# A change to a kernel

A Trainium2 kernel in raw Bass. Each change is traced through the code before it is run; then its result is given, and at the end why.

## The inputs

From the reference program:

~~~python
D_MODEL = 2048
BATCH = 1
SEQ = 512
DEPTH = 1
DEC_BATCH = 8
DEC_SEQ = 1
PAST_LEN = 2048
PAGE_SIZE = 128
N_HEADS = 16
N_KV_HEADS = 2
HEAD_DIM = 64
GROUP = N_HEADS // N_KV_HEADS
ATTN_WIDTH = N_HEADS * HEAD_DIM
KV_WIDTH = N_KV_HEADS * HEAD_DIM
WINDOW = 128
BLOCK = WINDOW
ROPE_THETA = 10000.0
CONV_WIDTH = D_MODEL // 2
CONV_K = 3
D_FF = 5632
PLE_DIM = 256
RMS_EPS = 1e-6
IN_COLS = ATTN_WIDTH + 2 * KV_WIDTH + 3 * CONV_WIDTH + 2 * D_MODEL
kernel_name = "hybrid_swa_sink_shortconv_convffn_step"
_drawn_inputs = setup_inputs
def setup_inputs(seed: int = 0) -> dict:
    key = jax.random.key(seed)
    ks = jax.random.split(key, 26)
    f32 = jnp.float32
    def nrm(k, shape, scale=1.0):
        return jax.random.normal(k, shape, f32) * scale
    def gain(k):
        return 1.0 + 0.05 * jax.random.normal(k, (DEPTH, D_MODEL), f32)
    return {
        "x_prompt": nrm(ks[0], (BATCH, SEQ, D_MODEL)),
        "x_sample": nrm(ks[1], (DEC_BATCH, DEC_SEQ, D_MODEL)),
        "state_attn_k": nrm(ks[2], (DEPTH, DEC_BATCH, WINDOW, N_KV_HEADS, HEAD_DIM)),
        "state_attn_v": nrm(ks[3], (DEPTH, DEC_BATCH, WINDOW, N_KV_HEADS, HEAD_DIM)),
        "state_conv": nrm(ks[4], (DEPTH, DEC_BATCH, CONV_K - 1, CONV_WIDTH)),
        "state_ffn_conv": nrm(ks[5], (DEPTH, DEC_BATCH, CONV_K - 1, D_FF)),
        "p_prompt": nrm(ks[6], (DEPTH, BATCH, SEQ, PLE_DIM)),
        "p_sample": nrm(ks[7], (DEPTH, DEC_BATCH, DEC_SEQ, PLE_DIM)),
        "norm_mix_pre": gain(ks[8]),
        "norm_mix_post": gain(ks[9]),
        "norm_ffn_pre": gain(ks[10]),
        "norm_ffn_post": gain(ks[11]),
        "w_in": nrm(ks[12], (DEPTH, D_MODEL, IN_COLS), D_MODEL ** -0.5),
        "attn_sinks": nrm(ks[13], (DEPTH, N_HEADS), 0.5),
        "conv_w": nrm(ks[14], (DEPTH, CONV_K, CONV_WIDTH), CONV_K ** -0.5),
        "w_attn_branch": nrm(ks[15], (DEPTH, ATTN_WIDTH, D_MODEL), ATTN_WIDTH ** -0.5),
        "w_conv_branch": nrm(ks[16], (DEPTH, CONV_WIDTH, D_MODEL), CONV_WIDTH ** -0.5),
        "b_gate": nrm(ks[17], (DEPTH, 2, D_MODEL), 0.02),
        "w_o": nrm(ks[18], (DEPTH, D_MODEL, D_MODEL), D_MODEL ** -0.5),
        "w_ffn_up": nrm(ks[19], (DEPTH, D_MODEL, 2 * D_FF), D_MODEL ** -0.5),
        "ffn_conv_w": nrm(ks[20], (DEPTH, CONV_K, D_FF), CONV_K ** -0.5),
        "ffn_conv_b": nrm(ks[21], (DEPTH, D_FF), 0.02),
        "w_ffn_down": nrm(ks[22], (DEPTH, D_FF, D_MODEL), D_FF ** -0.5),
        "w_ple": nrm(ks[23], (DEPTH, PLE_DIM, D_MODEL), PLE_DIM ** -0.5),
        "w_ple_gate": nrm(ks[24], (DEPTH, D_MODEL, D_MODEL), D_MODEL ** -0.5),
    }
def setup_inputs(seed=0):
    import zlib
    import numpy as np
    out = dict(_drawn_inputs(seed))
    spreads = {}
    factors = {'attn_sinks': 8.0, 'b_gate': 8.0, 'ffn_conv_b': 5.062}
    for name, (base, spread) in spreads.items():
        noise = np.random.default_rng([zlib.crc32(name.encode()), seed]).standard_normal(out[name].shape)
        drawn = base * np.exp(spread * noise) if base else spread * noise
        out[name] = __import__('jax').numpy.asarray(drawn.astype(out[name].dtype))
    for name, factor in factors.items():
        out[name] = (out[name] * factor).astype(out[name].dtype)
    return out
~~~

## The kernel

This version passes the check below. Parts that the changes do not touch are left out, as marked.

~~~python
from contextlib import ExitStack
import concourse.bass as bass
from concourse import mybir
import numpy as np
P = 128
D = 2048
KD = D // P
TP, TS = 512, 8
T = TP + TS
HALF = T // 2
HD, NH, NKV, GRP = 64, 16, 2, 8
KA = NH * HD // P
FF = 5632
KF = FF // P
# ... lines 15 to 20 left out
KH = 8
U_Q, U_CONV, U_SIG = 2, 6, 18
U_O, N_O = 32, KD // 2
U_UP = U_O + KD // 2
U_DOWN = U_UP + KF
DOWN_NK = (8, 8, 6)
U_GATE = U_DOWN + 8 * 3
U_END = U_GATE + KD // 2
SETS = ((0, U_O, 8), (U_O, 8, 8), (U_UP, KF, 8),
        (U_DOWN, 8, 8), (U_DOWN + 8, 8, 8), (U_DOWN + 16, 8, 6), (U_GATE, 8, 8))
NBR = 2 * KD
PLAIN = (0, U_UP, U_GATE)
# ... lines 33 to 60 left out
def build(nc, sstream, x_in, p_in, chan_in, sinkp_in, sinks_in, cstate_in, fstate_in,
# ... lines 62 to 65 left out
    with ExitStack() as ctx:
# ... lines 67 to 75 left out
        HB = KH * HALF * 4
        r_raw4 = region(4 * HB)
        r_op = region(10 * HB)
        r_w = region((8 + 1) * KH * P * 4 + 2 * 4 * 4 * P * 4)
# ... lines 80 to 86 left out
        s_raw = [[sub(f"s_raw{i}{q}", [P, KH * P]) for q in range(4)] for i in range(2)]
        s_one = sub("s_one", [P, KH * P])
# ... lines 89 to 91 left out
        raw4 = at("raw4", [P, 4, KH, HALF], r_raw4)
# ... lines 93 to 98 left out
        o_hi = [at(f"o_hi{j}", [P, KH, HALF], hi_at(j), f32r) for j in range(7)]
        slot_lo = {n: at(f"lo_{n}", [P, KH, HALF], slot_at[n], f32r) for n in SLOTS}
        slot_raw = {n: raw4[:, i, :, :] if i < 4 else at(f"raw_{n}", [P, KH, HALF], slot_at[n])
# ... lines 102 to 149 left out
        o[0] = o_w
        g_in = [sub(f"g_in{i}", [P, T]) for i in range(2)]
        ma_sb = sub("ma_sb", [P, T])
        assert o[0] <= r_g + KD * XB
        y_sb = at("y_sb", [P, KD, T], r_g)
        o[0] = r_g + 8 * XB
        fzb = [sub(f"fzb{i}", [P, T + 2]) for i in range(2)]
        fcv = sub("fcv", [P, T])
        ge = sub("ge", [P, T])
        g_half = [sub(f"g_half{i}", [P, HALF]) for i in range(2)]
        fo = [sub(f"fo{i}", [P, T]) for i in range(2)]
        assert o[0] <= r_g + KD * XB, (o[0] - r_g, KD * XB)
        o[0] = r_g
        d_sb = [sub(f"d_sb{i}", [P, 2, T]) for i in range(2)]
        pl_sb = [sub(f"pl_sb{i}", [P, 2, T]) for i in range(2)]
        xx_sb = [sub(f"xx_sb{i}", [P, 2, T]) for i in range(2)]
        assert o[0] <= r_g + KD * XB
        d_first = at("d_first", [P, 2, T], hi_at(6))
        pl_first = at("pl_first", [P, 2, T], hi_at(6) + 2 * XB)
        assert 4 * XB <= HB
        sq_h = at("sq_h", [P, 2, HALF], r_c)
        nv_s = at("nv_s", [P, T], r_c)
        o[0] = r_c
        ident = sub("ident", [P, P])
        rotm = sub("rotm", [P, P])
        sinkp = sub("sinkp", [P, NH])
        sinks = sub("sinks", [P, 1])
        cs_s = sub("cs_s", [P, KA, TS])
        o[0] = max(o[0], r_c + XB)
        chan = sub("chan", [P, NCHAN])
        ones = sub("ones", [P, P])
        rstd = sub("rstd", [P, T])
        sq_acc = at("sq_acc", [P, 2, HALF], o[0] - XB)
        fs_s = sub("fs_s", [P, KF, TS])
        ctail = sub("ctail", [P, KA, TS + 2])
        ftail = sub("ftail", [P, KF, TS + 2])
        small = sub("small", [P, 6, 8])
        table_out = sub("table_out", [P, 8])
        assert o[0] <= nc.sbuf_usable_end, (o[0], nc.sbuf_usable_end)
        def scratch(name, shape):
            return nc.dram_tensor(name, shape, f32, kind="Internal").ap()
        q_scr = scratch("q_scr", [P, KA, T])
        a_scr = scratch("a_scr", [P, KA, T])
        b_scr = scratch("b_scr", [P, KA, T])
        g_scr = scratch("g_scr", [KD, P, 2, T])
        x_scr = scratch("x_scr", [P, KD, T])
        x2_scr = scratch("x2_scr", [P, KD, T])
        ple_scr = scratch("ple_scr", [P, KD, T])
        f_scr = scratch("f_scr", [2, P, KF, HALF])
        pair = [ctx.enter_context(nc.psum_tensor(f"pair{i}", [P, 2, 512], f32)) for i in range(4)]
        bank = [pair[2][:, 0, :], pair[2][:, 1, :], pair[3][:, 0, :], pair[3][:, 1, :]]
        def both(i):
            return pair[i][:, :, 0:HALF]
        def two(ap):
            return ap.rearrange("p (h t) -> p h t", h=2)
        def set_of(u):
            return max(s for s, (u0, _, _) in enumerate(SETS) if u >= u0)
        def is_first(u):
            return u == SETS[set_of(u)][0]
        def is_last(u):
            return u == U_END - 1 or is_first(u + 1)
        def nk_of(u):
            return SETS[set_of(u)][2]
        def is_second(u):
# ... lines 214 to 231 stand in the diff
        BR_S = len(SPLIT)
        SPLIT += [("br", m, h) for m in range(NBR) for h in range(2)]
        SPLIT += split_of(range(U_O, U_UP))
        PLE_S = len(SPLIT)
        SPLIT += [("ple", i, 0) for i in range(NPH)]
        SPLIT += split_of(range(U_UP, U_END))
        place = {x: n for n, x in enumerate(SPLIT)}
        def s_of(u, j, h=0):
            return place[u, j, h]
        def used_by(n):
            u, j, h = SPLIT[n]
            if u == "br":
                return BR_H + 2 * j + h
            return PLE_H + j if u == "ple" else h_of(u, j, h)
        def split_src(n):
            u, j, h = SPLIT[n]
            if u == "br":
                r, q = R_BR + j // 4, j % 4
                return r, q, s_raw[r % 2][q][:, h * 4 * P:(h + 1) * 4 * P]
            if u == "ple":
                r, q = R_PLE, j // 2
                return r, q, s_raw[r % 2][q][:, (j % 2) * 4 * P:(j % 2 + 1) * 4 * P]
            return r_of(u), {0: 0, 3: 1, 6: 3}.get(j), w_src(u, j, h)
        def w_src(u, j, h):
            raw = s_raw[r_of(u) % 2]
            src = (raw[0], s_one, raw[0], raw[1], raw[2], raw[1], raw[3])[j]
            n = nk_of(u) // 2 * P
            return src[:, h * n:(h + 1) * n]
        def x_tile(k):
            return raw4[:, 0:2, k, :] if k < KH else raw4[:, 2:4, k - KH, :]
        HOLDS = [("11", "12", t2, "21", "4", b22, "6")
                 for t2, b22 in (("E", "A"), ("E", "A"), ("E", "A"), ("A", "E"), ("E", "A"),
                                 ("A", "E"), ("A", "E"))]
        def halves(s, h):
            kh = SETS[s][2] // 2
            return slice(h * kh, (h + 1) * kh)
        def raw_of(s, j):
            if s == S_GATE and j in (0, 3, 5):
                k0, half = {0: (0, 0), 3: (KH, 0), 5: (KH, 1)}[j]
                return y_sb[:, k0:k0 + KH, half * HALF:(half + 1) * HALF]
            return slot_raw[HOLDS[s][j]]
        def b12_of(s):
            return y_sb[:, 0:KH, HALF:T] if s == S_GATE else slot_raw["12"]
        def lo_of(s, j):
            return slot_lo[HOLDS[s][j]]
        def slot_free(eng, s, j):
            if s == 1:
                eng.wait_ge(v_used, BR_H + 2 * NBR)
            elif s:
                before = HOLDS[s - 1].index(HOLDS[s][j])
                eng.wait_ge(v_used, h_of(SETS[s][0] - 1, before, 1) + 1)
        def sem(name):
            return ctx.enter_context(nc.semaphore(name))
        chan_ready = sem("chan_ready")
        tab_ready = sem("tab_ready")
        p_ready = sem("p_ready")
        X_PARTS = ((0, 1), (1, 2), (2, 4), (4, 6), (6, 8), (8, 10), (10, 12), (12, 14), (14, 16))
        x_part = [sem(f"x_part{i}") for i in range(len(X_PARTS))]
        kv_first = sem("kv_first")
        bias_half = sem("bias_half")
        sq_ready = sem("sq_ready")
        sq_added = sem("sq_added")
        x_rdy = sem("x_rdy")
        kv_used = sem("kv_used")
# ... lines 296 to 356 left out
        v_used = sem("v_used")
# ... lines 358 to 361 left out
        o_hi_rdy = sem("o_hi_rdy")
        o_rdy = sem("o_rdy")
# ... lines 364 to 399 left out
        def _(sp):
            def load(r, parts=(2, 0, 1, 3)):
                nk = DOWN_NK[2] if r_of(U_DOWN + 16) <= r < r_of(U_GATE) else KH
                for q in parts:
                    if r - 2 == 0:
                        sp.wait_ge(kv_used, (8, 16, 8, 16)[q])
                    elif R_BR <= r - 2 < R_BR + NBR // 4:
                        sp.wait_ge(v_lo_rdy, s_of("br", 4 * (r - 2 - R_BR) + q, 1) + 1)
                    elif r - 2 == R_PLE:
                        sp.wait_ge(v_lo_rdy, PLE_S + 2 * q + 2)
                    elif r >= 2:
                        w, j = unit_of(r - 2), (5, 5, 4, 6)[q]
                        if w in PLAIN:
                            sp.wait_ge(v_used, h_of(w, 0) + (6, 14, 6, 14)[q])
                        elif in_fp32(w, j):
                            sp.wait_ge(v_used, h_of(w, j, 1) + 1)
                        else:
                            sp.wait_ge(v_lo_rdy, s_of(w, j, 1) + 1)
                    sp.dma_start(s_raw[r % 2][q][:, 0:nk * P], sstream[r, q, :, 0:nk * P])\
                      .then_inc(s_rdy[r % 2][q], 16)
            def kv_piece(q, a, b, done):
                c = slice(a % KH * P, (a % KH + b - a) * P)
                sp.dma_start(s_raw[0][q][:, c], sstream[0, q, :, c]).then_inc(done, 16)
            for i, (a, b) in enumerate(X_PARTS):
                sp.dma_start(x_raw[:, a:b, :], x_in[:, a:b, :]).then_inc(x_part[i], 16)
                for q in (a // KH, 2 + a // KH):
                    if i == 0:
                        kv_piece(q, 0, 2, kv_first)
                    elif i > 1:
                        kv_piece(q, a, b, s_rdy[0][q] if b % KH == 0 else x_part[i])
# ... lines 430 to 439 left out
            def h_store(u):
# ... lines 441 to 445 left out
                elif kind(u) == "B":
# ... lines 447 to 490 left out
            def x_piece(u, dram, n, slot):
                name, upper, half = PIECES[n]
                product_done(u, HOLDS[set_of(u)].index(slot))
                sp.dma_start(slot_raw[slot], dram[:, upper * KH:(upper + 1) * KH,
# ... lines 495 to 569 left out
            def gate_in(i):
                if i == 0:
                    sp.wait_ge(v_used, h_of(U_GATE - 1, 6, 1) + 1)
                if i == 1:
                    sp.wait_ge(v_used, h_of(U_GATE + 1, 5, 1) + 1)
                    sp.wait_ge(o_rdy, 14 * S_GATE + 2 * low_order(S_GATE).index(5) + 2)
                    sp.wait_ge(t4_done, 2 * S_GATE + 2)
# ... lines 577 to 599 left out
            load(r_of(U_GATE) + 2)
# ... lines 601 to 603 left out
            for i in range(1, 8):
                u = U_GATE + i
# ... lines 606 to 616 left out
        def _(pe):
            def quarter_of(k):
                return s_raw[0][k // KH], s_raw[0][2 + k // KH], slice(k % KH * P, (k % KH + 1) * P)
            def x_half(k, h):
                return raw4[:, 2 * (k // KH) + h, k % KH, :]
# ... lines 622 to 630 left out
            for k in range(KD):
# ... lines 632 to 634 left out
                for n, w in enumerate(quarter_of(k)[:2]):
                    if k == 0:
                        pe.wait_ge(kv_first, 32)
                    if k % KH == KH - 2:
                        pe.wait_ge(s_rdy[0][2 * n + k // KH], 16)
# ... lines 640 to 747 left out
            def banks_free(s, u, j, parity):
# ... lines 749 to 763 left out
                if isinstance(u, int) and u - 1 in PLAIN and j in (0, 3):
                    pe.wait_ge(c11_out if j == 0 else c22_out, u)
            def plain_unit(s):
                u, _, nk = SETS[s]
# ... lines 768 to 771 left out
                for k in range(nk * 2):
                    pe.wait_ge((h_rdy, None, h2_rdy, None, None, None, xn_rdy)[s],
                               (KD if s == S_GATE else 0) + k + 1)
                    for n, outs in enumerate((((0, 1), (1, 1)), ((0, 0), (1, 0)))):
                        q = 2 * n + k // KH
                        if k % KH == 0:
                            pe.wait_ge(s_rdy[r % 2][q], 16 * (r // 2 + 1))
                        for h in range(2):
                            src = (y_sb[:, k, h * HALF:(h + 1) * HALF] if s == S_GATE
                                   else x_half(k, h))
                            a, b = outs[h]
                            mm = pe.matmul(pair[a][:, b, 0:HALF],
                                           s_raw[r % 2][q][:, k % KH * P:(k % KH + 1) * P], src,
# ... lines 785 to 787 left out
            def raw_product(s, u, j, parity):
                nk = SETS[s][2]
# ... lines 790 to 794 left out
                for h in range(2):
# ... lines 796 to 803 left out
                    elif 3 <= s <= 5:
                        pe.wait_ge(f_in[{0: 0, 3: 2, 5: 3}[j]], 16 * (s - 2))
                    w = w_src(u, j, h)
                    for kk in range(kh):
                        k = h * kh + kk
                        if s == 1 and is_first(u) and j in (0, 3, 5):
                            pe.wait_ge(merged_ready, (k if j == 0 else KH + k) + 1)
# ... lines 811 to 814 left out
            def first_unit(s):
                if SETS[s][0] in PLAIN:
                    plain_unit(s)
                    return
                mixed_unit(s, SETS[s][0], 0)
            def mixed_unit(s, u, parity):
                for j in range(7):
                    if in_fp32(u, j):
                        raw_product(s, u, j, parity)
                    else:
                        split_product(s, u, j, parity, lambda h: (s_of(u, j, h) + 1, s_of(u, j, h) % 4))
            def second_unit(s):
                mixed_unit(s, SETS[s][0] + 1, 1)
            def split_product(s, u, j, parity, weights):
                nk = SETS[s][2]
# ... lines 830 to 833 left out
                for h in range(2):
                    pe.wait_ge(o_rdy, 14 * s + 2 * low_order(s).index(j) + h + 1)
# ... lines 836 to 845 left out
            def unit(s, u, parity, also={}):
                u0 = SETS[s][0]
                late = s_of(u0 + 2, 0) - 14 * (u0 + 2)
# ... lines 849 to 856 left out
            def units(s):
                u0, n, _ = SETS[s]
# ... lines 859 to 895 left out
            def branch_step(m, p, n):
                if isinstance(m, int) and m == 0:
                    pe.wait_ge(m_ready, 16)
                elif isinstance(m, int) and m == 1:
# ... lines 900 to 946 left out
            for s in range(2, S_GATE + 1):
                if s == S_GATE:
# ... lines 949 to 954 left out
        def _(act):
# ... lines 956 to 965 left out
            for i, (a, b) in enumerate(X_PARTS):
                act.wait_ge(x_part[i], 16 if i < 2 or b % KH == 0 else 48)
# ... lines 968 to 971 left out
                        act.wait_ge(sq_added, max(k - 2, 1))
                    nc.scalar.activation(sq_a[k % 2][:, :], x_raw[:, k, :], ACT.Square)\
                      .then_inc(sq_ready, 1)
            warm(ACT.Sqrt, 0)
            root(0)
            bias = chan[:, C_BGATE:C_BGATE + 2 * KD]
            nc.scalar.activation(bias, bias, ACT.Copy, scale=0.5).then_inc(bias_half, 1)
            warm(ACT.Exp, 1)
            def v_high(n):
                if n >= len(SPLIT):
                    return
                if n >= 4:
                    act.wait_ge(v_used, used_by(n - 4) + 1)
                u, j, h = SPLIT[n]
                r, q, src = split_src(n)
                if q is None:
                    act.wait_ge({1: s1_done, 2: s2_done, 4: s3_done, 5: s4_done}[j], 2 * (u - earlier(u)) + h + 1)
                else:
                    act.wait_ge(s_rdy[r % 2][q], 16 * (r // 2 + 1))
                width = src.shape[1]
                nc.scalar.activation(v_hi[:, n % 4, 0:width], src, ACT.Copy,
                                     scale=0.5 if u == "br" else 1.0).then_inc(v_hi_rdy, 1)
            def o_high(s, j):
                u0 = SETS[s][0]
                if s == 1 and j <= 4:
                    act.wait_ge(v_used, BR_H + (NBR if j < 4 else 2 * NBR))
                elif s == 2 and j == 0:
                    act.wait_ge(v_used, PLE_H + NPH)
                elif s:
                    act.wait_ge(v_used, h_of(u0 - 1, j, 1) + 1)
                if s == 2 and 1 <= j <= 4:
                    act.wait_ge(ple_stored[j - 1], 16)
                if s == 2 and j == 5:
                    act.wait_ge(sum_ready, 3)
                if s == S_GATE and j == 6:
                    act.wait_ge(y_stored[0], 32)
                for h in range(2):
                    if j in (1, 2, 4, 6):
                        act.wait_ge({1: t1_done, 2: t2_done, 4: t3_done, 6: t4_done}[j], 2 * s + h + 1)
                    elif 3 <= s <= 5:
                        act.wait_ge(f_in[{0: 0, 3: 2, 5: 3}[j]], 16 * (s - 2))
                    else:
                        act.wait_ge((h_rdy, merged_ready, h2_rdy, None, None, None, xn_rdy)[s],
                                    (KD if s == S_GATE else 0) + (4 * h + 4 if j == 0 else KH + 4 * h + 4))
                    nc.scalar.activation(o_hi[j][:, halves(s, h), :], raw_of(s, j)[:, halves(s, h), :],
                                         ACT.Copy).then_inc(o_hi_rdy, 1)
            def copied(u, j, dst, done):
                act.wait_ge(v_used, h_of(u, j, 1) + 1)
                a, b = ((0, u % 2), (1, 1), (0, u % 2))[j]
                nc.scalar.activation(dst, pair[a][:, b, 0:HALF], ACT.Copy).then_inc(done, 1)
            def first_unit(s, evac):
                u = SETS[s][0]
                nxt = s_of(u, 5)
                o_high(s, 5)
                evac(u, 0)
                evac(u, 3)
                o_high(s, 6)
                evac(u, 5)
                v_high(nxt)
                v_high(nxt + 1)
                v_high(nxt + 2)
                v_high(nxt + 3)
                evac(u, 9)
                o_high(s, 3)
                evac(u, 11)
# ... lines 1037 to 1043 stand in the diff
                                          (d22, (1, 0), c22_out), (d21, (0, 0), c21_out)):
                    if dst is not None:
                        nc.scalar.activation(dst, pair[a][:, b, 0:HALF], ACT.Copy).then_inc(done, 1)
            def second_unit(s, evac):
                u = SETS[s][0] + 1
                nxt = s_of(u + 1, 0)
# ... lines 1050 to 1061 stand in the diff
                v_high(now + 1)
                for i in range(14):
                    evac(u, i)
                    if i in (0, 1, 2):
                        o_high(s, (1, 2, 4)[i])
                    if i == 4:
                        v_high(now + 2)
                        v_high(now + 3)
                    if i in (6, 7):
                        v_high(now + i - 2)
                    if i >= 10:
                        v_high(nxt + i - 10)
            def unit(u, evac, ahead=14):
                n = s_of(u, 0)
                for i in range(14):
                    if (u, i // 2, i % 2) in place and s_of(u, i // 2, i % 2) + 4 < n + ahead:
                        v_high(s_of(u, i // 2, i % 2) + 4)
                    evac(u, i)
                    if u == U_GATE + 2 and i == 2:
                        o_high(S_GATE, 6)
            def by(s, evac, first=None, last=14):
                u0, n, _ = SETS[s]
                if u0 not in PLAIN:
                    first_unit(s, first or evac)
                second_unit(s, evac)
                for u in range(u0 + 2, u0 + n):
                    unit(u, evac, 16 if u == U_O - 1 else 18 if u == U_UP - 1 else 14 if u == u0 + n - 1 else 18)
            def sq_count(u, m):
                return 4 * (u - U_O) + m if u < U_UP else 1 + 4 * N_O + 4 * (u - U_DOWN - 16) + m
            def y_square(u, m):
                n = sq_count(u, m)
                if n >= 2:
                    act.wait_ge(sq_h_added, n)
                i = (u - U_O) if u < U_UP else (u - U_DOWN - 16)
                act.wait_ge((c11_out, c22_out, c12_out, c21_out)[m], u + 1)
                t, half = ((0, 0), (1, 1), (0, 1), (1, 0))[m]
                nc.scalar.activation(sq_h[:, (n if u < U_UP else n + 1) % 2, :],
                                     y_sb[:, 2 * i + t, half * HALF:(half + 1) * HALF],
                                     ACT.Square).then_inc(sq_h_rdy, 1)
            def y_evac(squares, copies):
                def evac(u, i):
                    n = (u - U_O) if u < U_UP else (u - U_DOWN) % 8
                    if u == U_DOWN + KH // 2 and i == 0:
                        act.wait_ge(f_stored[0], 32 * (KF // 2))
                        act.wait_ge(f_stored[1], 32 * (KF // 2))
                    if copies and i == (0 if is_first(u) else 1):
                        copied(u, 0, y_sb[:, 2 * n, 0:HALF], r1_out)
                    if copies and i == 3:
                        copied(u, 1, y_sb[:, 2 * n + 1, HALF:T], r5_out)
                    if copies and i == 5:
                        copied(u, 2, y_sb[:, 2 * n, HALF:T], r2_out)
                    if squares:
                        if i == 9:
                            y_square(u, 0)
                        if i == 11:
                            y_square(u, 1)
                        if i == 0 and not is_first(u):
                            y_square(u - 1, 2)
                        if i == 2 and not is_first(u):
                            y_square(u - 1, 3)
                return evac
            def p_high():
                act.wait_ge(p_ready, 16)
                for k in range(KP):
                    nc.scalar.activation(p_hi[:, k, :], p_raw[:, k, :], ACT.Copy).then_inc(p_split_hi, 1)
# ... lines 1127 to 1181 left out
            def h_evac(u, i):
# ... lines 1183 to 1186 left out
                if i == (0 if is_first(u) else 1):
# ... lines 1188 to 1229 left out
            v_high(BR_S + 2)
            v_high(BR_S + 3)
# ... lines 1232 to 1234 left out
            for m in range(NBR):
                if m + 2 < NBR:
                    v_high(BR_S + 2 * m + 4)
                    v_high(BR_S + 2 * m + 5)
# ... lines 1239 to 1260 left out
            for t in range(6):
                ple_evac(t)
                if t % 2 and t < 4:
                    v_high(PLE_S + 4 + t // 2)
            v_high(PLE_S + 6)
# ... lines 1266 to 1268 left out
            v_high(PLE_S + 7)
# ... lines 1270 to 1292 left out
            def up_evac(u, i):
# ... lines 1294 to 1298 left out
                if i == (0 if is_first(u) else 1):
# ... lines 1300 to 1325 left out
            y_square(U_GATE - 1, 2)
            y_square(U_GATE - 1, 3)
            root(3)
            warm(ACT.Sigmoid, 5)
            def d_of(u):
                return d_first if u == U_GATE else d_sb[u % 2]
# ... lines 1332 to 1336 left out
            def gate_evac(u, i):
                g = u - U_GATE
# ... lines 1339 to 1344 left out
                if i == (0 if is_first(u) else 1):
                    if g == 1:
                        act.wait_ge(x2_stored[0], 16)
                        act.wait_ge(o_rdy, 14 * S_GATE + 2)
                        act.wait_ge(t3_done, 2 * S_GATE + 2)
# ... lines 1350 to 1358 left out
            act.wait_ge(v_used, h_of(U_GATE - 1, 6, 1) + 1)
            d = d_first
            plain_unit(S_GATE, d[:, 0, 0:HALF], d[:, 0, HALF:T], d[:, 1, HALF:T], d[:, 1, 0:HALF])
            by(S_GATE, gate_evac)
# ... lines 1363 to 1365 left out
        def _(dve):
# ... lines 1367 to 1550 left out
            def v_low(n):
                if n >= len(SPLIT):
                    return
                dve.wait_ge(v_hi_rdy, n + 1)
                src = split_src(n)[2]
                width = src.shape[1]
                high = v_hi[:, n % 4, 0:width].bitcast(f32)
                if SPLIT[n][0] == "br":
                    ins = dve.scalar_tensor_tensor(out=v_lo[:, n % 4, 0:width], in0=src, scalar=0.5,
                                                   in1=high, op0=ALU.mult, op1=ALU.subtract)
                else:
                    ins = dve.tensor_tensor(v_lo[:, n % 4, 0:width], src, high, ALU.subtract)
                ins.then_inc(v_lo_rdy, 1)
# ... lines 1564 to 1569 left out
            def s1(u, h):
# ... lines 1571 to 1573 left out
                if u:
                    last = h if nk_of(u) == nk_of(u - 1) else 1
                    if is_second(u - 1) or is_first(u - 1) and u - 1 not in PLAIN:
                        dve.wait_ge(v_used, h_of(u - 1, 1, last) + 1)
                    if u - 1 not in PLAIN:
                        dve.wait_ge(s2_done, 2 * (u - 1 - earlier(u - 1)) + last + 1)
                dve.tensor_tensor(w_src(u, 1, h), quarter(u, 2, h), quarter(u, 3, h), ALU.add)\
                   .then_inc(s1_done, 1)
            def s3(u, h):
                if u >= U_END:
                    return
                loaded(u, 0)
                dve.tensor_tensor(quarter(u, 2, h), quarter(u, 0, h), quarter(u, 2, h), ALU.subtract)\
                   .then_inc(s3_done, 1)
            def s2(u, h):
                if u >= U_END:
                    return
                if in_fp32(u, 0):
                    dve.wait_ge(v_used, h_of(u, 0, h) + 1)
                dve.wait_ge(s1_done, 2 * (u - earlier(u)) + h + 1)
                dve.tensor_tensor(quarter(u, 0, h), w_src(u, 1, h), quarter(u, 0, h), ALU.subtract)\
                   .then_inc(s2_done, 1)
            def s4(u, h):
                loaded(u, 1)
                if in_fp32(u, 3):
                    dve.wait_ge(v_used, h_of(u, 3, h) + 1)
                dve.wait_ge(s2_done, 2 * (u - earlier(u)) + h + 1)
                dve.tensor_tensor(quarter(u, 1, h), quarter(u, 1, h), quarter(u, 0, h), ALU.subtract)\
                   .then_inc(s4_done, 1)
            def pieces(s, *ns):
                if 3 <= s <= 5:
                    for n in ns:
                        dve.wait_ge(f_in[n], 16 * (s - 2))
            def rows_done(u, k):
                dve.wait_ge(v_used, h_of(u, 0) + max(k - 1, 1))
            def t1(s, h):
                pieces(s, 0, 1)
                if s in (0, 2):
                    rows_done(SETS[s][0], 4 * h + 3)
                k = halves(s, h)
                dve.tensor_tensor(slot_raw["12"][:, k, :], b12_of(s)[:, k, :], raw_of(s, 0)[:, k, :],
                                  ALU.subtract).then_inc(t1_done, 1)
            def t2(s, h):
                pieces(s, 3)
                if h == 0:
                    slot_free(dve, s, 2)
                dve.wait_ge(t1_done, 2 * s + h + 1)
                k = halves(s, h)
                dve.tensor_tensor(raw_of(s, 2)[:, k, :], raw_of(s, 5)[:, k, :], raw_of(s, 1)[:, k, :],
                                  ALU.subtract).then_inc(t2_done, 1)
            def t3(s, h):
                if h == 0:
                    slot_free(dve, s, 4)
                dve.wait_ge(t2_done, 2 * s + h + 1)
                k = halves(s, h)
                dve.tensor_tensor(raw_of(s, 4)[:, k, :], raw_of(s, 2)[:, k, :], raw_of(s, 0)[:, k, :],
                                  ALU.subtract).then_inc(t3_done, 1)
            def t4(s, h):
                pieces(s, 2)
                if h == 0:
                    slot_free(dve, s, 6)
                k = halves(s, h)
                dve.tensor_tensor(raw_of(s, 6)[:, k, :], raw_of(s, 3)[:, k, :], raw_of(s, 2)[:, k, :],
                                  ALU.subtract).then_inc(t4_done, 1)
            def o_low(s, j):
                if s == S_GATE and j == 5:
                    slot_free(dve, s, 5)
                for h in range(2):
                    u = SETS[s][0]
                    if in_fp32(u + 1, j) and (s < S_GATE or j not in (0, 3, 5)):
                        dve.wait_ge(v_used, h_of(u + 1, j, h) + 1)
                    elif in_fp32(u, j) and u not in PLAIN:
                        dve.wait_ge(v_used, h_of(u, j, h) + 1)
                    dve.wait_ge(o_hi_rdy, 14 * s + 2 * high_order(s).index(j) + h + 1)
                    k = halves(s, h)
                    dve.tensor_tensor(lo_of(s, j)[:, k, :], raw_of(s, j)[:, k, :],
                                      o_hi[j][:, k, :].bitcast(f32), ALU.subtract).then_inc(o_rdy, 1)
            def both_halves(f, *a):
                f(*a, 0)
                f(*a, 1)
            def produced(u, j):
                dve.wait_ge(v_used, h_of(u, j, 1) + 1)
            def x_bank(u):
                return pair[0][:, u % 2, 0:HALF]
            y_bank, z_bank = pair[1][:, 0, 0:HALF], pair[1][:, 1, 0:HALF]
            def first_unit(s, evac):
                u = SETS[s][0]
                if s > 2:
                    both_halves(t1, s)
                both_halves(t2, s)
                evac(u, 0)
                both_halves(s2, u)
                evac(u, 1)
                now = s_of(u, 5)
                both_halves(t3, s)
                evac(u, 2)
                both_halves(t4, s)
                o_low(s, 5)
                evac(u, 5)
                s4(u, 0)
                v_low(now)
                s4(u, 1)
                v_low(now + 1)
                evac(u, 7)
                o_low(s, 6)
                v_low(now + 2)
                v_low(now + 3)
                evac(u, 9)
                both_halves(s1, u + 1)
                both_halves(s3, u + 1)
                evac(u, 11)
                o_low(s, 3)
                evac(u, 13)
            def plain_unit(s):
                u = SETS[s][0]
                both_halves(s1, u + 1)
                both_halves(s3, u + 1)
                both_halves(t1, s)
# ... lines 1692 to 1699 stand in the diff
                if u - 1 not in PLAIN:
                    now = s_of(u, 3)
                    v_low(now)
                    v_low(now + 1)
                    evac(u, 0)
                    both_halves(s2, u)
                    evac(u, 1)
                    o_low(s, 0)
                    both_halves(s4, u)
                    evac(u, 2)
                    v_low(now + 2)
                    v_low(now + 3)
                    evac(u, 3)
                    both_halves(s1, u + 1)
                    evac(u, 4)
                    o_low(s, 1)
                    evac(u, 5)
                    v_low(now + 4)
                    v_low(now + 5)
                    evac(u, 7)
                    o_low(s, 2)
                    both_halves(s3, u + 1)
                    evac(u, 9)
                    o_low(s, 4)
                    v_low(nxt)
                    v_low(nxt + 1)
                    evac(u, 11)
                    both_halves(s2, u + 1)
                    v_low(nxt + 2)
# ... lines 1729 to 1735 stand in the diff
                    if i in (0, 1):
                        s2(u, i)
                    if i in (2, 3):
                        s1(u + 1, i - 2)
                    if i in (6, 7):
# ... lines 1741 to 1748 stand in the diff
                        s2(u + 1, i - 11)
                evac(u, 13)
            def unit(u, evac, last):
                n = s_of(u, 0)
                ahead = 16 if u == U_O - 1 else 14 if last and u != U_UP - 1 else 18
                adds = set_of(u) in (4, 5)
                first = (1, 3, 5, 9) if adds else (9,)
                for i in range(14):
                    if i in first:
# ... lines 1758 to 1764 stand in the diff
                    if i in (8, 9) and u != U_O - 1 and u + 1 not in PLAIN:
                        s1(u + 1, i - 8)
                    if i in (10, 11) and u != U_O - 1 and u + 1 not in PLAIN:
                        s3(u + 1, i - 10)
                    if i in (12, 13) and not last:
                        s2(u + 1, i - 12)
                    if i not in first:
                        evac(u, i)
            def by(s, evac, first=None):
                u0, n, _ = SETS[s]
                if u0 in PLAIN:
                    plain_unit(s)
                else:
                    first_unit(s, first or evac)
                second_unit(s, evac)
                for u in range(u0 + 2, u0 + n):
                    unit(u, evac, u == u0 + n - 1)
            def sums(u, i, d11, d12, d22):
                if i == 7:
                    produced(u, 3)
                    dve.wait_ge(r1_out, u + 1 - earlier(u))
                    dve.tensor_tensor(d11, y_bank, d11, ALU.add).then_inc(c11_out, 1)
                if i == 9:
                    produced(u, 4)
                    dve.wait_ge(r5_out, u + 1 - earlier(u))
                    dve.tensor_tensor(d22, x_bank(u), d22, ALU.add).then_inc(c22_out, 1)
                if i == 11:
                    produced(u, 5)
                    dve.wait_ge(r2_out, u + 1 - earlier(u))
                    dve.tensor_tensor(d12, z_bank, d12, ALU.add).then_inc(c12_out, 1)
            def sq_count(u, m):
                return 4 * (u - U_O) + m if u < U_UP else 4 * N_O + 4 * (u - U_DOWN - 16) + m
            def add_square(u, m):
                n = sq_count(u, m)
                half = (0, 1, 1, 0)[m]
                dve.wait_ge(sq_h_rdy, n + 1)
                dve.wait_ge(sq_h_added, n + 1 if n < 4 * N_O else n + 2)
                dve.tensor_tensor(sq_acc[:, half, :], sq_acc[:, half, :], sq_h[:, n % 2, :], ALU.add)\
                   .then_inc(sq_h_added, 1)
            def y_evac(adds, squares=False):
                def evac(u, i):
                    n = (u - U_O) if u < U_UP else (u - U_DOWN) % 8
                    ta, tb = y_sb[:, 2 * n, :], y_sb[:, 2 * n + 1, :]
                    d11, d12, d21, d22 = ta[:, 0:HALF], ta[:, HALF:T], tb[:, 0:HALF], tb[:, HALF:T]
                    if adds and i == 1:
                        produced(u, 0)
                        dve.tensor_tensor(d11, x_bank(u), d11, ALU.add).then_inc(r1_out, 1)
                    if adds and i == (2 if is_first(u) else 3):
                        produced(u, 1)
                        dve.tensor_tensor(d22, z_bank, d22, ALU.add).then_inc(r5_out, 1)
                    if adds and i == 5:
                        produced(u, 2)
                        dve.tensor_tensor(d12, x_bank(u), d12, ALU.add).then_inc(r2_out, 1)
                    sums(u, i, d11, d12, d22)
                    if squares:
                        if i == 2 and not is_first(u):
                            add_square(u - 1, 2)
                        if i == 4 and not is_first(u):
                            add_square(u - 1, 3)
                        if i == 11:
                            add_square(u, 0)
                        if i == 13:
                            add_square(u, 1)
                    if i == 13:
# ... lines 1829 to 1932 left out
            v_low(BR_S + 2)
            v_low(BR_S + 3)
            for m in range(NBR):
                branch(m)
                if m + 2 < NBR:
                    v_low(BR_S + 2 * m + 4)
                    v_low(BR_S + 2 * m + 5)
                if 4 <= m < 4 + KA:
                    br_low(1, m - 4)
                if m == KD + KH + 1:
                    dve.wait_ge(merged_ready, KH)
# ... lines 1944 to 1973 left out
            v_low(PLE_S + 4)
            invert(1)
            v_low(PLE_S + 5)
            dve.wait_ge(rstd_ready, 2)
            new_x(C_MIXPOST, 0, {3: lambda: v_low(PLE_S + 6), 10: lambda: v_low(PLE_S + 7)})
# ... lines 1979 to 2044 left out
            add_square(U_GATE - 1, 2)
            add_square(U_GATE - 1, 3)
# ... lines 2047 to 2050 left out
            def d_of(u):
                return d_first if u == U_GATE else d_sb[u % 2]
            def gate_mul(u, n):
                i = u - U_GATE
# ... lines 2055 to 2058 left out
            def gate_add(u, n):
                i = u - U_GATE
# ... lines 2061 to 2066 left out
            def gate_evac(u, i):
                d = d_of(u)
                if u > U_GATE:
                    muls, adds = ((6, 7), (10, 11)) if u == U_GATE + 1 else ((1, 2), (3, 6))
# ... lines 2071 to 2078 left out
            by(S_GATE, gate_evac)
# ... lines 2080 to 2131 left out
def kernel(**inputs):
# ... lines 2133 to 2142 left out
    def quads(w1, w2, k1, k2):
        nk, nt = len(k1), w1.shape[1] // P
        out = np.zeros((nt, 4, P, KH * P), f)
# ... lines 2146 to 2152 left out
    def branch(w):
        return w.reshape(KA, P, KD, P).transpose(2, 1, 0, 3).reshape(KD // 4, 4, P, KH * P)
    lower, upper = range(KH), range(KH, 2 * KH)
# ... lines 2156 to 2158 left out
    ple = wp.reshape(KP, P, 4, 4, P).transpose(2, 1, 3, 0, 4).reshape(1, 4, P, KH * P)
# ... lines 2160 to 2162 left out
    sparts = [quads(kvw[:, 0:P], kvw[:, P:2 * P], lower, upper), gates[0:U_Q], pairs_of(qw[:, pairs]),
              conv.reshape(-1, 4, P, KH * P), gates[U_Q:],
# ... lines 2165 to 2241 left out
~~~

## The check

Each version is built for the chip and then run in the instruction-level simulator with its race detector on. The run must end, and the outputs must be finite and agree with the reference within bounds. A version can fail by a data race, a semaphore race, a deadlock, NaN or inf, wrong values, a read of memory that it has not written, or a refusal by the build. The simulator fills memory that was never written with NaN and refuses most reads of bytes that still belong to an earlier tile. The race detector takes semaphore waits and drains, with what follows from them, as order. Queue order serves between TensorE's matmuls and transposes, except in the row-tile case below; on another engine it does not order a compute instruction's write after an earlier compute instruction's read, whatever the distance. It also counts as data races, when nothing orders them, two engines on one PSUM bank and 32-partition quadrant, reads included; two matmuls from different row tiles of one tiling mode into one bank and quadrant; and two Pool instructions in which different Q7 cores both read or both write the same 16 partitions, the cores being counted from each operand's start partition. A wait on an engine's compute instruction covers its earlier compute instructions. Most reads of SBUF or PSUM bytes last written under another tensor's name are refused, padding included.

## Change 1, to the kernel above

~~~diff
--- before.py
+++ after.py
@@ -214,18 +214,20 @@
             return u > 0 and is_first(u - 1)
         def earlier(u, s=None):
             return sum(p <= (u if s is None else SETS[s][0]) for p in PLAIN)
+        S_GATE = len(SETS) - 1
         def in_fp32(u, j):
             s = set_of(u)
             if SETS[s][0] in PLAIN:
-                return is_first(u) or is_second(u)
+                return is_first(u) or is_second(u) and j not in ((5,) if s == S_GATE else (5, 6))
             return is_first(u) and j < 5 or is_second(u) and j in (0, 1, 2, 4)
-        S_GATE = len(SETS) - 1
         def low_order(s):
             if SETS[s][0] not in PLAIN:
                 return 5, 6, 3, 0, 1, 2, 4
-            return (0, 3, 1, 5, 2, 4, 6) if s == S_GATE else (0, 1, 2, 3, 4, 5, 6)
+            return (0, 3, 1, 5, 2, 4, 6) if s == S_GATE else (5, 6, 0, 1, 2, 3, 4)
         def high_order(s):
-            return (0, 1, 2, 3, 4, 5, 6) if SETS[s][0] in PLAIN else low_order(s)
+            if SETS[s][0] not in PLAIN:
+                return low_order(s)
+            return (0, 3, 5, 1, 2, 4, 6) if s == S_GATE else (0, 1, 2, 5, 6, 3, 4)
         def split_of(units):
             return [(u, j, h) for u in units for j in range(7) if not in_fp32(u, j) for h in range(2)]
         SPLIT = split_of(range(U_O))
@@ -1037,7 +1039,7 @@
                 o_high(s, 0)
             def plain_unit(s, d11, d12, d22, d21):
                 u = SETS[s][0]
-                for j in range(5):
+                for j in high_order(s)[0:6 if s == S_GATE else 5]:
                     o_high(s, j)
                 act.wait_ge(v_used, h_of(u, 6, 1) + 1)
                 for dst, (a, b), done in ((d11, (0, 1), c11_out), (d12, (1, 1), c12_out),
@@ -1050,12 +1052,14 @@
                 if u - 1 in PLAIN:
                     for i in range(14):
                         evac(u, i)
-                        if i == 1:
-                            o_high(s, 5)
-                        if u < U_GATE and i == 3:
-                            o_high(s, 6)
-                        if 8 <= i < 12:
-                            v_high(nxt + i - 8)
+                        if u < U_GATE and i in (1, 3):
+                            o_high(s, 3 + i // 2)
+                        if i in (7, 8):
+                            v_high(s_of(u, 5, i - 7))
+                        if u < U_GATE and i in (8, 9):
+                            v_high(s_of(u, 6, i - 8))
+                        if i >= 10:
+                            v_high(nxt + i - 10)
                     return
                 now = s_of(u, 3)
                 v_high(now)
@@ -1692,8 +1696,8 @@
                 both_halves(t2, s)
                 both_halves(t3, s)
                 both_halves(t4, s)
-                if s == S_GATE:
-                    o_low(s, 0)
+                for j in (0,) if s == S_GATE else (5, 6):
+                    o_low(s, j)
             def second_unit(s, evac):
                 u = SETS[s][0] + 1
                 nxt = s_of(u + 1, 0)
@@ -1729,7 +1733,7 @@
                     v_low(nxt + 3)
                     evac(u, 13)
                     return
-                lows = {1: 3, 3: 1, 4: 5, 5: 2, 9: 4} if s == S_GATE else {2 * j + 1: j for j in range(6)}
+                lows = {1: 3, 3: 1, 4: 5, 5: 2, 9: 4} if s == S_GATE else {1: 0, 3: 1, 5: 2, 8: 3, 9: 4}
                 for i in range(14):
                     if i < 13:
                         evac(u, i)
@@ -1741,8 +1745,13 @@
                         s4(u, i - 6)
                     if i in (8, 9):
                         s3(u + 1, i - 8)
+                    if i == 7:
+                        v_low(s_of(u, 5))
+                        v_low(s_of(u, 5) + 1)
                     if i in lows:
                         o_low(s, lows[i])
+                    if u < U_GATE and i in (8, 9):
+                        v_low(s_of(u, 6, i - 8))
                     if i >= 10:
                         v_low(nxt + i - 10)
                     if i in (11, 12):
@@ -1758,7 +1767,7 @@
                         evac(u, i)
                     if (u, i // 2, i % 2) in place and s_of(u, i // 2, i % 2) + 4 < n + ahead:
                         v_low(s_of(u, i // 2, i % 2) + 4)
-                    if is_second(u - 1) and u - 2 in PLAIN and i == (5 if u > U_GATE else 1):
+                    if u == U_GATE + 2 and i == 5:
                         o_low(set_of(u), 6)
                     if i in (4, 5):
                         s4(u, i - 4)
~~~

### Trace

1. Diff hunks in order.
   - `in_fp32`: second units of plain sets become split for j=5,6 (s=0,2) or j=5 (gate). `SPLIT` and the `v_hi`/`v_lo` ring places grow.
   - `low_order` and `high_order`: new `o_rdy` and `o_hi_rdy` indices for plain sets.
   - ACT `plain_unit`: o_high order follows `high_order`, six entries for the gate and five otherwise.
   - ACT `second_unit`: o_high 3 and 4 at i=1,3; new `v_high` calls at i=7..9; nxt calls at i=10..13.
   - DVE `plain_unit`: `o_low(s, 5)` and `o_low(s, 6)` are added for s=0,2.
   - DVE `second_unit`: `lows` is changed; new `v_low` calls at i=7,8,9.
   - DVE `unit`: the late `o_low(…, 6)` stays only for `U_GATE + 2`.

2. Split places. For u=1, (1,5,0),(1,5,1),(1,6,0),(1,6,1) take places 0 to 3, and (2,0,0) takes place 4. `split_src` for j=5 gives q=None and waits `s4_done` at 2*(1-1)+h+1, so 1 and 2. For j=6 it waits `s_rdy` of quarter 3. Both keys exist in the dictionaries, and every new `s_of(u, 5|6, h)` is in `place`; for the gate the j=6 calls are guarded by `u < U_GATE`. Names resolve.

3. Ring order. ACT issues `v_high` 0 at i=7, 1 and 2 at i=8, 3 at i=9, then 4..7 at i=10..13. DVE issues `v_low` 0 and 1 at i=7, 2 at i=8, 3 at i=9, then 4..7. Both sequences ascend, as the counts `v_hi_rdy` at n+1 and `v_lo_rdy` need. Place 4 reuses slot 0 and waits `used_by(0) + 1`, the end of product (1,5,0). The gate has two new places, (U_GATE+1,5,0) and (5,1), then nxt; these also ascend.

4. Can DVE at i=7 stall forever on `v_low` of (u,5,1)? It needs ACT's i=8, which follows `evac(u, 8)`. DVE has already issued `evac(u, 7)` and `s4(u, 1)` by then, so the printed sums for that step are out. The body of `h_evac` beyond its first lines is left out. Nothing printed forms a cycle.

5. o_hi counts. For s=0, `high_order` is (0,1,2,5,6,3,4). ACT `plain_unit` does 0,1,2,5,6; `second_unit` does `3 + i // 2`, giving 3 at i=1 and 4 at i=3. That is the order. For the gate it is (0,3,5,1,2,4) in plain, then 6 in `unit` at `U_GATE + 2`. The order matches.

6. o_lo counts. For s=0, `low_order` is (5,6,0,1,2,3,4). DVE does 5 and 6 in `plain_unit`, then 0,1,2,3,4 at i=1,3,5,8,9. `o_rdy` 1..4 then means j=5 and 6, which PE's `split_product` awaits for the second unit. The gate keeps 0,3,1,5,2,4,6. The counts agree.

7. What protects the new early `o_low(s, 5)`? Its first wait is
   `if in_fp32(u + 1, j) and (s < S_GATE or …): dve.wait_ge(v_used, h_of(u + 1, j, h) + 1)`.
   Under the old `in_fp32` this was true for j=5, so the write came after the second unit's raw product, and so after the whole plain unit on PE. With the new one `in_fp32(1, 5)` is False. The `elif` needs `u not in PLAIN`, and u=0 is in PLAIN. Both v_used waits vanish, leaving only `o_hi_rdy` at 14*0 + 2*3 + h + 1, so 7 and 8.

8. Which bytes does it write? `lo_of(0, 5)` is `slot_lo["A"]` at `slot_at["A"]`, and `raw_of(0, 5)` is `slot_raw["A"]`. The plain input tile lies in `raw4[:, 2:4, k - KH, :]` for k≥8, and j=5 multiplies the upper, second-half block, which is `raw4[:, 3]`. The line giving `slot_at` is left out, but raw and lo of one name are both declared from it. The sizes agree: `r_raw4` holds 4*HB and `r_op` 10*HB, namely seven `o_hi` plus three further slots, so there is no room for separate low parts. The removed wait on the raw product also makes sense only for an in-place overwrite. So `o_low(0, 5)` overwrites `raw4[:, 3]`: h=0 rows kk 0..3 (k=8..11), h=1 rows k=12..15.

9. Who else reads those bytes? PE's `plain_unit` reads `x_half(k, h)`, that is `raw4[:, 2 * (k // KH) + h, k % KH, :]`. For k=8..15 and h=1 this is index 3. Does DVE wait for those rows elsewhere?
   - `t1`: `rows_done(u, 4 * h + 3)` gives k=3 and k=7, so `v_used` at h_of+2 and h_of+6. Those are rows 0..7 only.
   - `t2`, `t3`, `t4`: `slot_free` does nothing for s=0; for s=2 it waits on the previous set's last unit. No row wait.
   - `s1(u + 1)`: `u - 1` is in PLAIN, so both of its v_used and s2_done branches are skipped.

10. Could ACT carry the order through `o_hi_rdy`? `o_high(0, 0)`, `(0, 1)`, `(0, 2)` and `(0, 5)` wait `h_rdy`, `t1_done`, `t2_done` and `h_rdy`. The line `act.wait_ge(v_used, h_of(u, 6, 1) + 1)` stands after the o_high loop, so it does not precede count 7. For s=2, `o_high(2, 0)` waits `PLE_H + NPH`, before this plain unit. `h_rdy` says rows are written, not read. No PE completion past row 7 is reached.

11. Would the accesses truly overlap? After row 7, PE has eight rows of four fp32 matmuls on 264 columns. DVE has the second half of `t1`, then six half-operations of 1056 elements, then the write. The Trainium skill's overview page says engines run in parallel and are ordered only by semaphores. The pair has no order on any schedule, and the detector counts it.

12. DVE's own read of "A" in `t2` does close: ACT's `o_high(0, 2)` waits `t2_done` 1 and 2 before `o_high(0, 5)`, whose count `o_low` awaits. `o_low(0, 6)` writes slot "6", which the plain unit does not read, after `t4_done` through ACT. The gate's `o_low(s, 0)` reads `y_sb` and writes a distinct slot.

13. Forecast: set 0's `o_low(0, 5)` writes the low part over raw slot "A" while PE's plain unit may still read rows 8 to 15 there, since the `in_fp32` change drops the only v_used wait. Set 2 repeats it. This pair is unordered on every schedule, and the counts elsewhere agree, so a data race is expected first; wrong values would only be its consequence.

Verdict before the run: it fails with a data race (chance of passing: 5 in 100).

### Result

The version failed with a data race.

~~~text
RaceCondition: Single-core race (core 0)
WRITE(lo_A_72) without proper synchronization with prior op READ(raw4_60) which is PE instruction #111, but this WRITE is only synchronized with PE instructions through #107.
Prior Instruction I-1798 :  PE Matmult out=[dt.float32@pair1_set:[[1024, 128], [1, 260]]] in=[dt.float32@raw4_60_set+6240:[[8320, 128], [1, 260]], dt.float32@s_raw13_56_set:[[1024, 128], [1, 128]]] start_tensor_calc=False stop_tensor_calc=False tile_size=(128, 128) tile_position=(0, 0)  update:S[v_used]++1
Current Instruction I-20185 : DVE TensorTensor wait:S[o_hi_rdy]>=7 out=[dt.float32r@lo_A_72_set:[[2080, 128], [1, 1040]]] in=[dt.float32@raw4_60_set+6240:[[8320, 128], [1, 1040]], dt.float32@o_hi5_67_set:[[2080, 128], [1, 1040]]] op=AluOpType.subtract  update:S[o_rdy]++1
~~~

## Trying a fix

Steps 7 to 10 found it: `lo_A_72` at +6240 is `raw4[:, 3]`, PE #111 is row 8's last reader, and #107 ends row 7. A repair must make `o_low` wait for rows 11 and 15 by half, in sets 0 and 2.

~~~diff
--- before.py
+++ after.py
@@ -1649,4 +1649,6 @@
                     elif in_fp32(u, j) and u not in PLAIN:
                         dve.wait_ge(v_used, h_of(u, j, h) + 1)
+                    elif s in (0, 2) and j == 5:
+                        rows_done(u, KH + 4 * h + 3)
                     dve.wait_ge(o_hi_rdy, 14 * s + 2 * high_order(s).index(j) + h + 1)
                     k = halves(s, h)
~~~

The halves now wait for `v_used` at `h_of(u, 0)` plus 10 and plus 14, the ends of rows 11 and 15, so every plain read of the bytes overwritten comes first. The plain unit needs no `o_rdy`, so the wait should close no cycle. The remaining risk is a second fault: `o_high` for 5 and 6 now runs earlier, over bytes whose former users are partly left out. That makes passing likely, not certain. Chance of passing: 70 in 100.

The patched version passed the check.

The check accepts the ordering in sets 0 and 2 together; neither was tried alone, and nothing ran on a chip. The patch cures the fault: each half waits for the last row that it overwrites. The first half of `o_low(s, 5)` may still overlap the plain unit's rows 12 to 15; the second half, and `o_low(s, 6)` queued behind it, now come after the plain unit's last row. The cause's "`lo_A_72` at +6240" misplaces the offset, which the message prints with `raw4_60_set`. That the plain unit "needs no `o_rdy`" rests partly on left-out lines.

## Why change 1 failed

The rule is the Trainium skill's architecture overview: engines run in parallel, ordered only by semaphores, and unsynced access to shared memory is a real hazard. Before the change, the wait for the second unit's raw product of j=5 also protected the plain unit's reads, since PE completes that product after the whole plain unit.

On a chip PE could multiply low parts in place of the raw input; how often is not run.

The trace in hindsight. The forecast was right. Steps 7 to 10 decided it: the lost `v_used` wait, the overlay of slot "A" on `raw4[:, 3]`, `t1` reaching only row 7, and no later row carried by ACT.

Step 11 is false in two numbers. It says "264 columns", but HALF is (512 + 8)/2 = 260; and "1056 elements", but a half is 4·260 = 1040. Neither affects the finding.

Step 8 rested on the left-out `slot_at` line and inferred the overlay from region sizes; the result settles that doubt. Its clause that raw and lo of one name are both declared from `slot_at` is false for this slot: `slot_raw` takes `raw4[:, i, :, :]` where `i < 4`. Step 4 left `h_evac`'s body open; the patched version, which keeps those calls, ran to its end, so no deadlock follows there. The repeat in set 2, named in step 13, was not reported by the failing run, which names set 0's write; the patched version's `s in (0, 2)` wait covers it too.

To carry over. When a change drops a wait before a write, check which other accesses of the bytes that wait also ordered, here the plain unit's reads of its later rows, and compare what the remaining waits cover, here rows up to 7, with the last access of the bytes overwritten.
